# A change to a kernel

A Trainium2 kernel in raw Bass. Each change is traced through the code before it is run; then its result is given, and at the end why.

## The inputs

From the reference program:

~~~python
D_MODEL = 1024
BATCH = 1
SEQ = 256
DEPTH = 2
N_MIXERS = 4
GRID_W = 64
CONV_K = 5
NORM_EPS = 1e-6
GDN_HEADS = 8
GDN_DK = 128
GDN_DV = 128
GDN_CHUNK = 64
GDN_QK = GDN_HEADS * GDN_DK
GDN_V = GDN_HEADS * GDN_DV
GDN_CONV_CH = 2 * GDN_QK + GDN_V
GDN_IN = GDN_CONV_CH + GDN_V + 4 * GDN_HEADS
SSD_INNER = 2 * D_MODEL
SSD_HEADDIM = 64
SSD_HEADS = SSD_INNER // SSD_HEADDIM
SSD_GROUPS = 4
SSD_STATE = 128
SSD_CHUNK = 64
SSD_BC = SSD_GROUPS * SSD_STATE
SSD_CONV_CH = SSD_INNER + 2 * SSD_BC
SSD_IN = SSD_INNER + SSD_CONV_CH + 2 * SSD_HEADS
SWA_HEADS = 16
SWA_KV_HEADS = 4
SWA_HEADDIM = 64
SWA_WINDOW = 128
SWA_IN = (SWA_HEADS + 2 * SWA_KV_HEADS) * SWA_HEADDIM
SWA_OUT = SWA_HEADS * SWA_HEADDIM
ROPE_THETA = 10000.0
NA_HEADS = 16
NA_HEADDIM = 64
NA_ROWS = 8
NA_COLS = 16
NA_WIDTH = NA_HEADS * NA_HEADDIM
NA_IN = 3 * NA_WIDTH
PEER_HEADS = 8
PEER_NKEYS = 128
PEER_EXPERTS = PEER_NKEYS * PEER_NKEYS
PEER_QDIM = 256
PEER_HALF = PEER_QDIM // 2
PEER_TOPK = 16
~~~

The reference program's inputs, by name, type and shape:

~~~text
x: float32 [1, 256, 1024]
norm_mix: float32 [2, 1024]
norm_ffn: float32 [2, 1024]
norm_final: float32 [1024]
gdn_w_in: float32 [1, 1024, 4128]
gdn_conv: float32 [1, 5, 3072]
gdn_a_log: float32 [1, 2, 8]
gdn_dt_bias: float32 [1, 2, 8]
gdn_norm: float32 [1, 128]
gdn_w_out: float32 [1, 1024, 1024]
ssd_w_in: float32 [1, 1024, 5184]
ssd_conv: float32 [1, 5, 3072]
ssd_conv_b: float32 [1, 3072]
ssd_a_log: float32 [1, 2, 32]
ssd_dt_bias: float32 [1, 2, 32]
ssd_d: float32 [1, 32]
ssd_norm: float32 [1, 2048]
ssd_w_out: float32 [1, 2048, 1024]
swa_w_in: float32 [0, 1024, 1536]
swa_sink: float32 [0, 16]
swa_w_out: float32 [0, 1024, 1024]
na_w_in: float32 [0, 1024, 3072]
na_rpb: float32 [0, 16, 15, 31]
na_w_out: float32 [0, 1024, 1024]
peer_w_q: float32 [2, 1024, 2048]
peer_keys: float32 [2, 8, 2, 128, 128]
peer_u: float32 [2, 16384, 1024]
peer_v: float32 [2, 16384, 1024]
~~~

## The kernel

This version passes the check below. Parts that the changes do not touch are left out, as marked.

~~~python
from contextlib import ExitStack
import numpy as np
import concourse.bass as bass
from concourse import mybir
F32 = mybir.dt.float32
F32R = mybir.dt.float32r
U32 = mybir.dt.uint32
ALU = mybir.AluOpType
ACT = mybir.ActivationFunctionType
AX = mybir.AxisListType
P = 128
D = 1024
KD = D // P
T = 256
NT = T // P
EPS = 1e-6
TAPS = 5
GH = 8
GC = 3 * GH
GSYS = 2 * GH * NT
GPAIR = GH * NT
GB = GPAIR // 4
LEVELS = 7
SH = 32
SP_ = 64
SG = 4
SR = SH // SG
SI = SH * SP_
SX = SI // P
SC = SX + 2 * SG
PH = 8
HP = 2 * PH
TOPK = 16
NEG = -3.0e38
# ... lines 35 to 40 stand in the diff
    j, i = np.arange(P)[:, None], np.arange(P)[None, :]
    rows = [j == i, j <= i, j >= i, np.ones((P, P)), np.broadcast_to(i, (P, P))]
    levels = [(i // (1 << level)) ^ 1 == j // (1 << level) for level in range(LEVELS)]
    return [np.stack([np.asarray(r, np.float32) for r in m], axis=1) for m in (rows, levels)]
C_EYE, C_UPI, C_LOI, C_ONE, C_IOTA, C_ALL = range(6)
def weight_stream(a):
    order = []
    order += [(("gq", m), a["gdn_qkv"][m]) for m in range(GC)]
    for hf in range(2):
        order += [(("gz", hf, k), a["gdn_z"][hf, k]) for k in range(KD // 2)]
    order += [(("go", k), a["gdn_out"][k]) for k in range(GH)]
    tables = []
    def peer(lyr):
        run = [(("pq", lyr, m), a["peer_wq"][lyr, m]) for m in range(HP)]
        tables.append(len(order) + len(run))
        return run + [None] * (2 * P)
    order += peer(0)
    order += [(("sx", m), a["ssd_xbc"][m]) for m in range(SC)]
    for nb in range(SG):
        order += [(("sz", nb, k), a["ssd_z"][nb, k]) for k in range(KD // 2)]
    order += [(("so", k), a["ssd_out"][k]) for k in range(SX)]
    order += peer(1)
    return order, {o[0]: n for n, o in enumerate(order) if o is not None}, tables
def hybrid_encoder(nc, a, out):
    order, at, tables = weight_stream(a)
    ctx = ExitStack()
    with ctx:
        def sb(name, shape, dt=F32):
            return ctx.enter_context(nc.sbuf_tensor(name, shape, dt))
        def sem(name):
            return ctx.enter_context(nc.semaphore(name))
        PS = [ctx.enter_context(nc.psum_tensor(f"bank{i}", [P, 512], F32)) for i in range(8)]
        def cutter(tensor, size):
            at_column = [0]
            def take(*shape, dt=None):
                n = int(np.prod(shape))
                v = tensor[:, at_column[0]:at_column[0] + n]
                at_column[0] += n
# ... lines 79 to 85 left out
            take.at = at_column
# ... lines 87 to 91 left out
        def turned(i):
            return 0 if i % 2 else 4
        x_sb = sb("x_sb", [P, NT, D])
        hT = [sb("hT_" + s, [P, KD, T], F32R) for s in ("hi", "lo")]
        ring = sb("ring", [P, RING, D])
        w_part = [sb("w_" + s, [P, SPLIT, D // 2], F32R) for s in ("hi", "lo")]
        p_ag = [sb("p_ag_" + s, [P, 2, T], F32R) for s in ("hi", "lo")]
        const = sb("const", [P, C_ALL, P])
# ... lines 100 to 102 left out
        h_tok = arena[:, 14336:14336 + NT * D].rearrange("p (t d) -> p t d", t=NT)
        h_junk = arena[:, 18432:18432 + D]
        last_gain = ring[:, 0, :]
        ident = const[:, C_EYE, :]
        upper = const[:, C_UPI, :]
        lower = const[:, C_LOI, :]
        ones = const[:, C_ONE, :]
        iota = const[:, C_IOTA, :]
        tiny = cutter(small, 1660)
        norm_w = tiny(4, KD)
        n_ss = tiny(2, NT)
        n_ms, n_root, n_inv, n_new, n_rstd, n_idle = (tiny(NT) for _ in range(6))
# ... lines 115 to 129 left out
        g_siluz = take(NT, D)
# ... lines 131 to 174 left out
        s_tok = take(NT, SI)
        s_siluz = take(NT, SI)
        s_y = take(NT, SI)
        s_skip = take(NT, SI)
        s_CB = take(SG, NT, 2, P)
        s_gain = take(SI)
        s_acc = s_gain[:, 0:4 * T].rearrange("p (s w) -> p s w", s=4)
        s_E = take(2, NT, 3, P)
        s_M = take(2, NT, 2, P)
        s_junk = take(512)
        take = cutter(arena, P * T)
        take(EARLY * T)
        p_qT = take(HP, T)
        p_s = take(NT, HP, P)
        p_cand = take(NT * PH, TOPK * TOPK)
        p_kT = flat(p_cand, "h k")[:, 0:HP * P].rearrange("p (h k) -> p h k", h=HP)
        p_hot = flat(p_qT, "h t").rearrange("p (h k) -> p h k", h=NT * PH)
        p_top = take(NT, HP, TOPK)
        p_idx = take(NT, HP, TOPK, dt=U32)
        p_idxf = take(NT, HP, TOPK)
        p_best = take(NT * PH, TOPK)
        p_pos = take(NT * PH, TOPK, dt=U32)
        p_ab = take(2, NT * PH, TOPK, dt=U32)
        p_abf = take(2, NT * PH, TOPK)
        p_sum, p_rsum = take(NT * PH), take(NT * PH)
        p_key = take(2, NT * PH, TOPK)
        p_gate = take(NT * PH, TOPK)
        p_live = 3 * NT * PH * TOPK
        p_live_end = take.at[0]
        p_map = arena[:, :].rearrange("p (i t) -> p i t", i=P)
        take = cutter(work, 2304)
        p_T = take(3, T)
        p_A = take(8, P)
        p_B = [flat(v[:, :, :], "s t").rearrange("p (s d) -> p s d", s=4) for v in p_ag]
        p_minus = g_scratch[:, 0:T]
        p_minus_key = g_scratch[:, T:2 * T]
        p_act = take(2, T)
        row = [flat(p_ag[0][i * SH:(i + 1) * SH, :, :], "s t") for i in range(2)]
# ... lines 213 to 219 stand in the diff
        hi_ready, lo_ready = sem("hi_ready"), sem("lo_ready")
        half_used = sem("half_used")
        dve_chain = sem("dve_chain")
        n_sq, n_mean, n_rooted, n_h, n_hTps, n_hT = (sem("n_" + s) for s in (
            "squares", "mean", "root", "h", "hT_psum", "hT"))
        row_hi, row_lo, picks, n_hTlo, oT_lo, keys_loaded, s_wg_loaded = sem("row_hi"), sem("row_lo"), sem("picks"), sem("n_hT_lo"), sem("oT_lo"), sem("keys_loaded"), sem("s_wg_loaded")
        x_added = sem("x_added")
        oT_psum, oT_ready, o_ready = sem("oT_psum"), sem("oT_ready"), sem("o_ready")
        SEM = {s: sem(s) for s in (
            "g_wg_hi g_wg_lo g_lg_ps g_lg_sb s_wg_hi s_wg_lo s_lg_ps s_lg_sb g_zraw g_beta_sum g_gate_ps g_zs g_centred g_conved g_silued g_gateb g_gact g_gexp g_gg g_betas g_cum g_cumsb g_exps "
            "g_tokps g_toksb g_sqsum g_mean g_root g_qk g_backps g_backsb g_bc g_minus g_E g_kq g_Ah g_A g_P g_mask g_Yps g_Y "
            "g_Zps g_TT g_eye g_XT g_Xps g_X g_kS g_U0 g_vn0 g_S1ps g_S1 g_RQ g_v1 g_int g_U1 g_vn1 g_Ops g_O g_osum g_omean g_oroot g_gz "
            "s_gate_ps s_gateb s_gexp s_yg s_zs s_centred s_conved s_silued s_gact s_da s_cum s_cumsb s_nac s_tokps s_toksb s_skip "
            "s_cbps s_cb s_bc s_floor s_logdt masked s_zraw s_e s_sum s_m s_yps s_y s_ss s_mean s_root "
            "p_q p_sps p_s p_ex p_exd p_key p_Tps p_Tsb p_hot p_hotS p_hotB p_dist p_mapps p_mul p_gelu p_gated p_ag_hi p_ag "
            "finished stored").split()}
        N_SMALL = 11
# ... lines 237 to 243 stand in the diff
                sp.dma_start(ring[:, n % RING, :], order[n][1]).then_inc(landed[n % RING], 16)
            def load_tables(lyr):
                n0 = tables[lyr]
                U, V = a["peer_u"][lyr], a["peer_v"][lyr]
                def one(k, table, i, it=0, tiles=0):
                    sp.wait_ge(lo_ready, it * 8 + 2 * (n0 + k - RING + 1))
                    src = table[bass.ds(it * tiles + i, 1)].rearrange("a p c -> p (a c)") if tiles else table[i]
                    sp.dma_start(ring[:, (n0 + k) % RING, :], src).then_inc(landed[(n0 + k) % RING], 16)
                for base, table in ((0, U), (P, V)):
                    with sp.Fori(0, P // 4) as it:
                        for q in range(4):
                            one(base + q, table, q, it, 4)
            n = 0
            while n < len(order):
                if order[n] is None:
                    load_tables(0 if n == tables[0] else 1)
                    n += 2 * P
                else:
                    load_unit(n)
# ... lines 263 to 271 stand in the diff
                return pe.matmul(o, w, r, start=first, stop=last)
            def part_mm(o, w, r, first, last):
                mm(o, w(0), r(0), first, False)
                mm(o, w(0), r(1), False, False)
                return mm(o, w(1), r(0), False, last)
            def half(n, hf, it=0, step=0):
# ... lines 278 to 283 stand in the diff
                        for t in range(NT):
                            k = 2 * b + kk
                            last = pe.transpose(PS[turned(i) + b][:, (2 * kk + t) * P:(2 * kk + t + 1) * P],
                                                h_tok[:, t, k * P:(k + 1) * P], ident)
                    last.then_inc(n_hTps, 1)
            def await_h(fresh, k):
                if fresh is not None:
                    pe.wait_ge(n_hTlo, KD * fresh + k + 1)
            def by_token(name, bank, first, end):
                for q in range(first, end):
                    for kk in range(2):
                        k = 2 * q + kk
                        s = half(at[(*name, q)], kk)
                        for t in range(NT):
                            last = part_mm(PS[bank + t][:, :], lambda p: hT[p][:, k, t * P:(t + 1) * P],
                                           lambda p: w_part[p][:, s, :], k == 0, k == KD - 1)
                        last.then_inc(half_used, 1)
            def columns(o, n, it=0, step=0, fresh=None):
                for hf in range(2):
                    s = half(n, hf, it, step)
                    for kk in range(KD // 2):
                        k = KD // 2 * hf + kk
                        await_h(fresh, k)
                        last = part_mm(o, lambda p: w_part[p][:, s, kk * P:(kk + 1) * P],
                                       lambda p: hT[p][:, k, :], k == 0, k == KD - 1)
                    last.then_inc(half_used, 1)
            def rows_of(n, src, first, last_one, it=0, step=0):
                for hf in range(2):
                    s = half(n, hf, it, step)
                    for t in range(NT):
                        last = part_mm(PS[4 + 2 * t + hf][:, :], lambda p: src(p, t),
                                       lambda p: w_part[p][:, s, :], first, last_one)
                    last.then_inc(half_used, 1)
            def by_channel(name, bank, fresh=None):
                columns(PS[bank][:, 0:T], at[name], fresh=fresh)
            def out_row(name, k, tiles):
                rows_of(at[(name, k)], lambda p, t: hT[p][:, k % KD, t * P:(t + 1) * P], k == 0, k == tiles - 1)
            def spread_row(bank, h):
                mm(bank[:, :], pick[:, h:h + 1].to_broadcast([P, P]), s_row[:, :], True, False)
                both = mask[:, 0:4 * P].rearrange("p (d o i) -> p d o i", d=2, o=2)[:, :, 0:1, :].to_broadcast([P, 2, NT, P])
                return mm(bank[:, :].rearrange("p (d c i) -> p d c i", d=2, c=NT), mask[:, 3 * P:4 * P], both, False, True)
            def gate_logits(wg, n):
                for k in range(KD):
                    last = part_mm(PS[3][0:n, 0:T], lambda p: wg[p][:, k, :], lambda p: hT[p][:, k, :], k == 0, k == KD - 1)
                return last
            def turn_logits(lg, n):
                for t in range(NT):
                    last = pe.transpose(PS[3][:, T + t * n:T + (t + 1) * n], lg[0:n, t * P:(t + 1) * P], ident[0:n, 0:n])
                return last
            def gdn():
                def turn_tok(gi):
# ... lines 335 to 337 left out
                    for t in range(NT):
                        for e in range(2):
                            last = pe.transpose(PS[4 + gi % 3][:, (2 * t + e) * P:(2 * t + e + 1) * P],
                                                g_feat[:, 2 * gi + e, t * P:(t + 1) * P], ident)
# ... lines 342 to 369 left out
                for gi in range(GH):
# ... lines 371 to 375 left out
                    for e in range(2):
                        for t in range(NT):
                            last = pe.transpose(PS[4 + gi % 4][:, (2 * e + t) * P:(2 * e + t + 1) * P],
                                                g_tok[:, t, 2 * gi + e, :], ident)
# ... lines 380 to 402 left out
                def x_step(n):
# ... lines 404 to 407 left out
                    for e in range(4):
                        last = pe.transpose(PS[4 + n % 2][:, e * P:(e + 1) * P], g_XT[:, 4 * b + e, :], ident)
# ... lines 410 to 420 left out
                def z_step(n):
                    level, b = divmod(n, GB)
# ... lines 423 to 478 left out
                for t in range(NT):
                    pe.wait_ge(o_ready, t + 1)
                    for b in range(4):
                        for kk in range(2):
                            last = pe.transpose(PS[b][:, (2 * kk + t) * P:(2 * kk + t + 1) * P],
                                                g_o[:, t * GH + 2 * b + kk, :], ident)
# ... lines 485 to 487 left out
                for k in range(GH):
                    out_row("go", k, GH)
            def ssd():
                def turn_tok(gi):
# ... lines 492 to 494 left out
                    for t in range(NT):
                        for e in range(2):
                            last = pe.transpose(PS[4 + gi % 3][:, (2 * t + e) * P:(2 * t + e + 1) * P],
                                                s_feat[:, 2 * gi + e, t * P:(t + 1) * P], ident)
# ... lines 499 to 514 left out
                for m in range(SC):
                    if m >= CONV_BANKS:
                        pe.wait_ge(SEM["s_conved"], m - CONV_BANKS + 1)
                    by_channel(("sx", m), m % CONV_BANKS, None if m else 2)
# ... lines 519 to 563 left out
                def gate_half(h):
# ... lines 565 to 568 left out
                    s = half(at[("sz", nb, q)], kk)
                    for t in range(NT):
                        last = part_mm(PS[6 + t][:, :], lambda p: hT[p][:, k, t * P:(t + 1) * P],
# ... lines 572 to 585 left out
                def turn_y(gi):
# ... lines 587 to 589 left out
                    for kk in range(2):
                        for t in range(NT):
                            k = 2 * gi + kk
                            last = pe.transpose(PS[gi % 4][:, (2 * kk + t) * P:(2 * kk + t + 1) * P],
                                                s_y[:, t, k * P:(k + 1) * P], ident)
# ... lines 595 to 597 left out
                for k in range(SX):
                    if k % 2 == 0:
                        pe.wait_ge(oT_lo, 4 + k // 2 + 1)
                    out_row("so", k, SX)
                    if k % 2 and k // 2 + 4 < SX // 2:
                        turn_y(k // 2 + 4)
            def route(lyr):
                for m in range(HP):
                    if m >= 2:
                        pe.wait_ge(SEM["p_q"], HP * lyr + m - 1)
                    by_channel(("pq", lyr, m), 4 + m % 2, None if m else 2 * lyr + 1)
# ... lines 609 to 625 left out
            def experts(lyr):
                n0 = tables[lyr]
# ... lines 628 to 633 left out
                mm(PS[7][:, T:T + P], ident, iota)
                for e in range(2):
                    for t in range(NT):
                        v = flat(p_key[:, e, t * PH:(t + 1) * PH, :], "h k")
                        pe.transpose(PS[6][:, e * T + t * P:e * T + (t + 1) * P], v, ident)
                for t in range(NT):
                    last = pe.transpose(PS[7][:, t * P:(t + 1) * P], flat(p_gate[:, t * PH:(t + 1) * PH, :], "h k"), ident)
# ... lines 641 to 684 left out
        def _(dve):
            chain = [0]
            def link(ins):
                chain[0] += 1
                ins.then_inc(dve_chain, 1)
# ... lines 690 to 700 left out
            def norm_stats(i):
                dve.wait_ge(n_sq, 2 * NT * (i + 1))
                dve.scalar_tensor_tensor(n_ms, n_ss[:, 0], EPS, n_ss[:, 1], ALU.add, ALU.add).then_inc(n_mean, 1)
# ... lines 704 to 706 left out
                link(dve.tensor_tensor(n_inv, n_inv, n_root, ALU.mult))
                link(dve.tensor_tensor(n_new, n_inv, n_root, ALU.mult))
                link(dve.scalar_tensor_tensor(n_rstd, n_new, 3.0, n_inv, ALU.subtract, ALU.mult))
            def norm(i):
                norm_stats(i)
                for b in range(4):
                    for t in range(NT):
                        c = slice(2 * b * P, 2 * (b + 1) * P)
                        dve.tensor_scalar(h_tok[:, t, c], x_sb[:, t, c], n_rstd[:, t:t + 1], -0.5, ALU.mult, ALU.mult).then_inc(n_h, 1)
                for k in range(KD):
                    if k % 2 == 0:
                        dve.wait_ge(n_hT, KD * i + k + 2)
                    dve.scalar_tensor_tensor(hT[1][:, k, :], PS[turned(i) + k // 2][:, (k % 2) * T:(k % 2 + 1) * T], norm_w[:, i, k:k + 1],
                                             hT[0][:, k, :].bitcast(F32), ALU.mult, ALU.subtract).then_inc(n_hTlo, 1)
# ... lines 721 to 723 left out
            def rest_of_oT(base, gi):
                dve.wait_ge(oT_ready, base + gi + 1)
                b = gi % 4
                dve.tensor_tensor(hT[1][:, 2 * b:2 * b + 2, :], PS[b][:, :].rearrange("p (e t) -> p e t", e=2),
                                  hT[0][:, 2 * b:2 * b + 2, :].bitcast(F32), ALU.subtract).then_inc(oT_lo, 1)
            def rest_of_unit(n, it=0, step=0):
                for hf in range(2):
                    rest_of_half(n, hf, it, step)
            def rest_of_half(n, hf, it=0, step=0):
                dve.wait_ge(hi_ready, it * step + (2 * n + hf + 1))
                s = (2 * n + hf) % SPLIT
                dve.tensor_tensor(w_part[1][:, s, :], ring[:, n % RING, hf * 512:(hf + 1) * 512],
                                  w_part[0][:, s, :].bitcast(F32), ALU.subtract).then_inc(lo_ready, 1)
            def residual(last_unit):
                for hf in range(2):
                    dve.wait_ge(half_used, 2 * last_unit + hf + 1)
                    for t in range(NT):
                        v = x_sb[:, t, hf * 512:(hf + 1) * 512]
                        dve.tensor_tensor(v, PS[4 + 2 * t + hf][:, :], v, ALU.add).then_inc(x_added, 1)
            def make_mask():
# ... lines 744 to 746 left out
                dve.tensor_copy(mask[:, 3 * P:4 * P], ident).then_inc(SEM["masked"], 1)
            def conv(m, acc, taps, centred, conved):
                dve.wait_ge(centred, m + 1)
                bank = PS[m % CONV_BANKS]
                for j in (0, 1, 3, 4):
# ... lines 752 to 754 left out
                    ins = dve.scalar_tensor_tensor(o, bank[:, lo + s:hi + s], taps[:, m, j:j + 1], o, ALU.mult, ALU.add)
                    if j < TAPS - 1:
                        link(ins)
                    else:
                        ins.then_inc(conved, 1)
            def gdn():
# ... lines 761 to 774 left out
                dve.wait_ge(small_loaded, 16 * N_SMALL)
# ... lines 776 to 780 left out
                for m in range(GC):
# ... lines 782 to 796 left out
                    if m == 7:
                        dve.tensor_scalar(p_ag[0][:, 1, :], flat(const[:, 0:2, :], "m i"), 0.0, None, ALU.mult)
# ... lines 799 to 831 left out
                def mask_y(n):
                    level, b = divmod(n, GB)
# ... lines 834 to 836 left out
                def extend(n):
                    level, b = divmod(n, GB)
# ... lines 839 to 903 left out
                residual(at[("go", GH - 1)])
            def ssd():
# ... lines 906 to 958 left out
                def gate_out(g):
                    dve.wait_ge(half_used, 2 * (at[("sz", g, 3)] + 1))
                    for t in range(NT):
                        dve.tensor_copy(s_siluz[:, t, g * 512:(g + 1) * 512], PS[6 + t][:, :]).then_inc(SEM["s_zraw"], 1)
                def gate_rest(h):
                    rest_of_half(at[("sz", 0, 0)] + h // 2 + 2, h % 2)
                dve.wait_ge(lo_ready, 2 * at[("sz", 0, 2)])
# ... lines 966 to 982 left out
                dve.wait_ge(gain_loaded, 16)
# ... lines 984 to 990 left out
                residual(at[("so", SX - 1)])
# ... lines 992 to 1001 left out
            def route(lyr):
# ... lines 1003 to 1028 left out
                lane = const[:, C_IOTA, 0:TOPK].rearrange("p (o q k) -> p o q k", o=1, q=1)
# ... lines 1030 to 1078 left out
                        if not last or q < 3:
                            one_hots(it, q + 1, first)
                        if isinstance(it, int):
                            weigh_hidden(EARLY + 4 * it + q)
                        else:
                            weigh_hidden(EARLY + q, it)
                one_hots(0, 0, True)
                maps_and_hidden(0, True)
                with dve.Fori(1, T // 16 - 1) as it:
                    maps_and_hidden(it)
                maps_and_hidden(T // 16 - 1, last=True)
                weigh_maps(T // 16, -1)
            def experts(lyr):
                n0 = tables[lyr]
                n1, n3 = n0 + P, n0 + 2 * P
                def link_in_loop(ins, it, tiles, count):
                    ins.then_inc(SEM["p_ag_hi"], 1)
                    dve.wait_ge(SEM["p_ag_hi"], it * tiles + (count + 1))
                def parts(i, it=0, tiles=0):
                    if tiles or i >= 2:
                        dve.wait_ge(half_used, it * 8 + 2 * (n1 + i - 1))
                    v = flat(p_map[:, bass.ds(it * tiles + i, 1), :], "i t") if tiles else p_map[:, i, :]
                    link_in_loop(dve.tensor_copy(p_ag[0][:, i % 2, :], v), it, tiles, P * lyr + i)
                    dve.tensor_tensor(p_ag[1][:, i % 2, :], v, p_ag[0][:, i % 2, :].bitcast(F32),
                                      ALU.subtract).then_inc(SEM["p_ag"], 1)
                dve.wait_ge(SEM["p_mul"], 64 * (lyr + 1))
                parts(0)
                parts(1)
                for i in range(EARLY + T // 4, P):
                    dve.wait_ge(SEM["p_gelu"], P * lyr + i + 1)
                    dve.tensor_tensor(p_map[:, i, :], p_act[:, i % 2, :], p_map[:, i, :], ALU.mult).then_inc(SEM["p_gated"], 1)
                dve.wait_ge(SEM["p_gated"], (P - EARLY) * (lyr + 1))
                dve.wait_ge(lo_ready, 2 * (n1 + 2))
                with dve.Fori(0, P // 4 - 1) as it:
                    for i in range(4):
                        rest_of_unit(n1 + i + 2, it, 8)
                        parts(i + 2, it, 4)
                for i in range(P - 4, P - 2):
# ... lines 1117 to 1123 stand in the diff
            route(0)
            experts(0)
            norm(2)
            ssd()
            norm(3)
            route(1)
            experts(1)
            norm_stats(4)
# ... lines 1132 to 1139 stand in the diff
                return act.activation(o, i, ACT.Copy, scale=scale)
            def split_half(n, hf, it=0, step=0):
                if n >= len(order):
                    return
                if hf == 0:
                    act.wait_ge(landed[n % RING], it * (step * 16 // (2 * RING)) + 16 * (n // RING + 1))
                if 2 * n + hf >= SPLIT:
                    act.wait_ge(half_used, it * step + (2 * n + hf + 1 - SPLIT))
                copy(w_part[0][:, (2 * n + hf) % SPLIT, :], ring[:, n % RING, hf * 512:(hf + 1) * 512]).then_inc(hi_ready, 1)
            def split(n, it=0, step=0):
# ... lines 1150 to 1171 stand in the diff
                if i == 0:
                    split(0)
                    split(1)
                    act.wait_ge(const_loaded, 32)
                for k in range(KD):
                    act.wait_ge(n_hTps, 4 * i + k // 2 + 1)
                    copy(hT[0][:, k, :], PS[turned(i) + k // 2][:, (k % 2) * T:(k % 2 + 1) * T], norm_w[:, i, k:k + 1]).then_inc(n_hT, 1)
            def rows_out(heads):
                copy(row[0][0:heads, :], PS[7][0:heads, :]).then_inc(row_hi, 1)
                copy(pick[0:SH, :], const[0:SH, C_EYE, 0:SH]).then_inc(picks, 1)
                copy(pick[SH:2 * SH, :], const[SH:2 * SH, C_EYE, SH:2 * SH]).then_inc(picks, 1)
                copy(pick[2 * SH:P, :], const[2 * SH:P, C_EYE, 0:SH]).then_inc(picks, 1)
            def softplus_tail(ab, exps, n):
                act.wait_ge(exps, n)
                return act.activation(ab, ab, ACT.Ln, bias=1.0)
            def gdn():
                def gate_exps():
                    act.wait_ge(SEM["g_gateb"], 1)
                    logits = PS[3][:, T:T + 64].rearrange("p (t c) -> p t c", t=NT)
                    act.activation(g_beta, logits[:, :, 16:32], ACT.Exp, scale=-1.0).then_inc(SEM["g_betas"], 1)
                    act.activation(g_nega, g_alog, ACT.Exp)
                    act.activation(g_ab, g_ab, ACT.Exp).then_inc(SEM["g_gexp"], 1)
                def z_out(hf, bank):
                    act.wait_ge(half_used, 2 * (at[("gz", hf, 3)] + 1))
                    for t in range(NT):
                        copy(g_siluz[:, t, hf * 512:(hf + 1) * 512], PS[bank + t][:, :]).then_inc(SEM["g_zraw"], 1)
                def silu(m):
                    act.wait_ge(SEM["g_conved"], m + 1)
                    act.activation(g_feat[:, m, :], g_acc[:, m % 4, :], ACT.Silu).then_inc(SEM["g_silued"], 1)
                act.wait_ge(small_loaded, 16 * N_SMALL)
                for m in range(GC):
                    split_half(at[("gq", m)] + 2, 0)
                    act.wait_ge(half_used, 2 * (at[("gq", m)] + 1))
                    copy(g_acc[:, m % 4, :], PS[m % CONV_BANKS][:, 0:T], g_conv[:, m, 2:3]).then_inc(SEM["g_centred"], 1)
                    split_half(at[("gq", m)] + 2, 1)
                    if m:
                        silu(m - 1)
                    if m in (1, 2, 4, 6):
                        s = slice((m - 1 if m < 3 else m // 2) * 8, (m if m < 3 else m // 2 + 1) * 8)
                        copy(g_TT[:, s, :], const[:, C_EYE:C_EYE + 1, :].to_broadcast([P, 8, P])).then_inc(SEM["g_eye"], 1)
# ... lines 1212 to 1217 left out
                    if m >= 7 and m % 2 and (m - 7) // 2 < GH:
# ... lines 1219 to 1222 left out
                        for t in range(NT):
                            for e in range(2):
                                last = act.activation(h_junk[:, (2 * t + e) * P:(2 * t + e + 1) * P], g_tok[:, t, 2 * gi + e, :],
                                                      ACT.Square, accum_out=g_ss[:, t, 2 * gi + e:2 * gi + e + 1])
                        last.then_inc(SEM["g_sqsum"], 1)
                silu(GC - 1)
                z = at[("gz", 0, 0)]
                split(z + 2)
                act.wait_ge(SEM["g_mean"], 1)
                act.activation(g_root, g_ms, ACT.Sqrt).then_inc(SEM["g_root"], 1)
# ... lines 1233 to 1253 left out
                def pick_xt(n):
                    level, b = divmod(n, GB)
# ... lines 1256 to 1277 left out
                for t in range(NT):
                    for s in range(t * GH, (t + 1) * GH):
                        if s % 4 == 0:
                            act.wait_ge(SEM["g_O"], s // 4 + 1)
                        last = act.activation(g_sq[:, s, :], g_o[:, s, :], ACT.Square, accum_out=g_ss[:, 0, s:s + 1])
# ... lines 1283 to 1285 left out
                    act.activation(g_root[:, 0, s], g_ms[:, 0, s], ACT.Sqrt).then_inc(SEM["g_oroot"], 1)
                for b in range(4):
                    act.wait_ge(oT_psum, b + 1)
                    copy(hT[0][:, 2 * b:2 * b + 2, :], PS[b][:, :].rearrange("p (e t) -> p e t", e=2)).then_inc(oT_ready, 1)
                for k in range(GH - 1):
                    split(at[("go", k)] + 2)
            def ssd():
# ... lines 1293 to 1295 left out
                for m in range(SC):
                    split_half(at[("sx", m)] + 2, 0)
                    act.wait_ge(half_used, 2 * (at[("sx", m)] + 1))
                    copy(s_acc[:, m % 4, :], PS[m % CONV_BANKS][:, 0:T], s_conv[:, m, 2:3]).then_inc(SEM["s_centred"], 1)
                    split_half(at[("sx", m)] + 2, 1)
# ... lines 1301 to 1316 left out
                def group_gate(g):
                    for t in range(NT):
# ... lines 1319 to 1322 left out
                        else:
                            act.wait_ge(half_used, 2 * (at[("sz", g, 3)] + 1))
                            act.activation(v, PS[6 + t][:, :], ACT.Silu).then_inc(SEM["s_zs"], 1)
                def group_squares(g):
                    for t in range(NT):
                        act.wait_ge(SEM["s_yg"], 2 * g + t + 1)
                        act.activation(s_junk, s_y[:, t, g * 512:(g + 1) * 512], ACT.Square,
                                       accum_out=s_ss[:, t, g:g + 1]).then_inc(SEM["s_ss"], 1)
                        act.wait_ge(SEM["s_ss"], 2 * g + t + 1)
                for h in range(SH):
# ... lines 1333 to 1341 left out
                    split_half(at[("sz", 0, 0)] + h // 2 + 2, h % 2)
# ... lines 1343 to 1347 left out
                act.activation(n_idle, n_root, ACT.Sqrt)
                group_squares(SG - 1)
                act.wait_ge(SEM["s_mean"], 1)
                act.activation(s_root, s_ms, ACT.Sqrt).then_inc(SEM["s_root"], 1)
                def y_out(gi):
                    act.wait_ge(oT_psum, 4 + gi + 1)
                    b = gi % 4
                    copy(hT[0][:, 2 * b:2 * b + 2, :], PS[b][:, :].rearrange("p (e t) -> p e t", e=2)).then_inc(oT_ready, 1)
                for gi in range(4):
                    y_out(gi)
                for k in range(SX):
                    if k < SX - 1:
                        split(at[("so", k)] + 2)
                    if k % 2 and k // 2 + 4 < SX // 2:
                        y_out(k // 2 + 4)
            def route(lyr):
                for m in range(HP):
                    split_half(at[("pq", lyr, m)] + 2, 0)
                    act.wait_ge(half_used, 2 * (at[("pq", lyr, m)] + 1))
                    copy(p_qT[:, m, :], PS[4 + m % 2][:, 0:T]).then_inc(SEM["p_q"], 1)
                    split_half(at[("pq", lyr, m)] + 2, 1)
# ... lines 1369 to 1372 left out
            def experts(lyr):
                n0 = tables[lyr]
# ... lines 1375 to 1398 left out
                def weighed_rows(it, q, first=False):
# ... lines 1400 to 1406 left out
                    for e in range(2):
                        tok = bass.ds(it * 16 + (4 * q + 2 + e), 1)
                        row = p_A[:, 4 * (q % 2) + 2 + e, :]
                        act.activation(row, row, ACT.Relu, bias=p_T[:, 2, tok], scale=p_minus[:, tok]).then_inc(SEM["p_hotS"], 1)
# ... lines 1411 to 1428 left out
                        split(n1 + i + 2, it, 8)
                for i in range(P - 4, P - 1):
                    split(n1 + i + 2)
            act.dma_start(const[:, :, :], a["const"]).then_inc(const_loaded, 16)
            act.dma_start(norm_w, a["norms"]).then_inc(const_loaded, 16)
            norm(0)
            gdn()
            norm(1)
            route(0)
            experts(0)
            norm(2)
            ssd()
            norm(3)
            route(1)
            experts(1)
            norm_squares(4)
        @block.gpsimd
        def _(pool):
            def rows(v, n):
                return v.rearrange("p (o c) -> p o c", o=1).to_broadcast([v.shape[0], n, v.shape[1]])
            def wide(v, n):
                return v.rearrange("p (a o) -> p a o", o=1).to_broadcast([v.shape[0], v.shape[1], n])
            loads = [(levels, a["levels"]), (g_conv, a["gdn_conv"]), (g_wg, a["gdn_gates"]),
                     (g_bias, a["gdn_dt_bias"].partition_broadcast(P)), (g_alog, a["gdn_a_log"].partition_broadcast(P)),
                     (g_gain[:, 0, :], a["gdn_norm"].partition_broadcast(P)),
                     (s_conv, a["ssd_conv"]), (s_cbias, a["ssd_conv_b"]),
                     (s_bias, a["ssd_dt_bias"].partition_broadcast(P)), (s_alog, a["ssd_a_log"].partition_broadcast(P)),
                     (s_D, a["ssd_d"].partition_broadcast(P))]
            assert len(loads) == N_SMALL
            for o, i in loads:
                pool.dma_start(o, i).then_inc(small_loaded, 16)
            def rest_of_unit(n, it=0, step=0):
                for hf in range(2):
                    pool.wait_ge(hi_ready, it * step + (2 * n + hf + 1))
                    s = (2 * n + hf) % SPLIT
                    pool.tensor_tensor(w_part[1][:, s, :], ring[:, n % RING, hf * 512:(hf + 1) * 512],
                                       w_part[0][:, s, :].bitcast(F32), ALU.subtract).then_inc(lo_ready, 1)
            def rest_of_units(first, end):
# ... lines 1467 to 1473 stand in the diff
            def load_keys(lyr):
                pool.wait_ge(x_added, 8 * lyr + 4)
                pool.dma_start(p_kT, a["peer_kT"][lyr]).then_inc(keys_loaded, 16)
            def split_gates(wg, parts, hi, lo):
                pool.tensor_copy(parts[0], wg).then_inc(hi, 1)
                pool.wait_ge(hi, 1)
                pool.tensor_tensor(parts[1], wg, parts[0].bitcast(F32), ALU.subtract).then_inc(lo, 1)
            pool.wait_ge(small_loaded, 16 * N_SMALL)
            split_gates(g_wg, g_wgs, SEM["g_wg_hi"], SEM["g_wg_lo"])
            rest_of_units(0, at[("go", 2)])
            for b in range(GB):
                pool.wait_ge(SEM["g_Ah"], 2 * (b + 1))
                s = slice(4 * b, 4 * b + 4)
                pool.tensor_tensor(g_AP[:, s, :], g_AP[:, s, :], g_Af[:, s, :], ALU.add).then_inc(SEM["g_A"], 1)
                pool.wait_ge(SEM["g_A"], b + 1)
                pool.tensor_tensor(g_Af[:, s, :], g_AP[:, s, :], rows(levels[:, 0, :], 4), ALU.mult).then_inc(SEM["g_mask"], 1)
            pool.wait_ge(SEM["g_TT"], GB)
            pool.wait_ge(SEM["g_U0"], 1)
            for q4 in range(4):
                d, h0 = q4 // 2, 4 * (q4 % 2)
                pool.tensor_tensor(g_kS[:, 4 * q4:4 * q4 + 4, :], g_tok[:, d, GH + h0:GH + h0 + 4, :],
                                   wide(g_wx[:, d, d * GH + h0:d * GH + h0 + 4], P), ALU.mult).then_inc(SEM["g_kS"], 1)
            for t in range(NT):
# ... lines 1497 to 1512 stand in the diff
            pool.dma_start(s_gain, a["ssd_norm"].partition_broadcast(P)).then_inc(gain_loaded, 16)
            pool.wait_ge(SEM["s_toksb"], SX // 2)
            def skip(g):
                for t in range(NT):
                    v = slice(g * 512, (g + 1) * 512)
                    pool.tensor_tensor(s_skip[:, t, v].rearrange("p (h d) -> p h d", h=SR),
                                       s_tok[:, t, v].rearrange("p (h d) -> p h d", h=SR),
                                       wide(s_D[:, g * SR:(g + 1) * SR], SP_), ALU.mult).then_inc(SEM["s_skip"], 1)
            for h in range(SH):
                pool.wait_ge(SEM["s_e"], h + 1)
                e = s_E[:, h % 2]
                pool.tensor_tensor(e[:, :, 0, :], e[:, :, 0, :], e[:, :, 2, :], ALU.add).then_inc(SEM["s_sum"], 1)
                if h % SR == 1:
                    skip(h // SR)
                if h > SR and h % SR == 4:
                    g = h // SR - 1
                    pool.wait_ge(SEM["s_y"], 2 * (g + 1))
                    for t in range(NT):
                        pool.wait_ge(SEM["s_zs"], 2 * g + t + 1)
# ... lines 1532 to 1538 stand in the diff
    c = np.ascontiguousarray
    def by_token(w):
        n = w.shape[1] // 512
        return c(w.reshape(KD // 2, 2, P, n, 512).transpose(3, 0, 2, 1, 4).reshape(n, KD // 2, P, D))
    def by_channel(w):
        n = w.shape[1] // P
        return c(w.reshape(KD, P, n, P).transpose(2, 1, 0, 3).reshape(n, P, D))
    def gates(w):
        return c(w.reshape(KD, P, -1).transpose(1, 0, 2))
    def taps(w):
        return c(w.reshape(TAPS, -1, P).transpose(2, 1, 0))
    masks, levels = host_constants()
    g, s = i["gdn_w_in"][0], i["ssd_w_in"][0]
    qkv, ch = GC * P, SC * P
    return {
        "x": c(i["x"][0].reshape(NT, P, D).transpose(1, 0, 2)),
        "const": masks, "levels": levels.astype(np.float16),
        "norms": c(np.stack([i["norm_mix"][0], i["norm_ffn"][0], i["norm_mix"][1], i["norm_ffn"][1]])
                   .reshape(4, KD, P).transpose(2, 0, 1)),
        "norm_final": i["norm_final"],
        "gdn_qkv": by_channel(g[:, :qkv]), "gdn_z": by_token(g[:, qkv:qkv + D]), "gdn_gates": gates(g[:, qkv + D:]),
        "gdn_conv": taps(i["gdn_conv"][0]), "gdn_a_log": c(i["gdn_a_log"][0].reshape(-1)),
        "gdn_dt_bias": c(i["gdn_dt_bias"][0].reshape(-1)), "gdn_norm": c(i["gdn_norm"][0]),
        "gdn_out": c(i["gdn_w_out"][0].reshape(GH, P, D)),
        "ssd_z": by_token(s[:, :SI]), "ssd_xbc": by_channel(s[:, SI:SI + ch]), "ssd_gates": gates(s[:, SI + ch:]),
        "ssd_conv": taps(i["ssd_conv"][0]), "ssd_conv_b": c(i["ssd_conv_b"][0].reshape(SC, P).T),
        "ssd_a_log": c(i["ssd_a_log"][0].reshape(-1)), "ssd_dt_bias": c(i["ssd_dt_bias"][0].reshape(-1)),
        "ssd_d": c(i["ssd_d"][0]), "ssd_norm": c(i["ssd_norm"][0]), "ssd_out": c(i["ssd_w_out"][0].reshape(SX, P, D)),
        "peer_wq": np.stack([by_channel(i["peer_w_q"][n]) for n in range(2)]),
        "peer_kT": c(i["peer_keys"].reshape(2, HP, P, P).transpose(0, 3, 1, 2)),
        "peer_u": c(i["peer_u"].reshape(2, P, P, KD, P).transpose(0, 1, 4, 3, 2).reshape(2, P, P, D)),
        "peer_v": c(i["peer_v"].reshape(2, P, P, D)),
    }
def kernel(**inputs):
    import concourse.bacc as _bacc
    from concourse.bass_utils import run_bass_kernel_spmd as _run
    arrays = layout({k: np.asarray(v) for k, v in inputs.items()})
    nc = _bacc.Bacc("TRN2", target_bir_lowering=False, num_devices=1)
    a = {k: nc.dram_tensor(f"in_{k}", v.shape, mybir.dt.from_np(v.dtype), kind="ExternalInput").ap()
         for k, v in arrays.items()}
    out = nc.dram_tensor("out", (P, NT, D), F32, kind="ExternalOutput").ap()
# ... lines 1580 to 1582 left out
    return np.ascontiguousarray(got.transpose(1, 0, 2)).reshape(1, T, D)
~~~

## The check

Each version is built for the chip and then run in the instruction-level simulator with its race detector on. The run must end, and the outputs must be finite and agree with the reference within bounds. A version can fail by a data race, a semaphore race, a deadlock, NaN or inf, wrong values, a read of memory that it has not written, or a refusal by the build. The simulator fills memory that was never written with NaN and refuses most reads of bytes that still belong to an earlier tile.

## Change 1, to the kernel above

~~~diff
--- before.py
+++ after.py
@@ -35,6 +35,7 @@
 RING = 4
 SPLIT = 4
 EARLY = 56
+KEEP_WARM = 18
 EXP_AT, TURN_AT = 36, 48
 CONV_BANKS = 3
 def host_constants():
@@ -213,7 +214,8 @@
         pick = sb("pick", [P, SH], F32R)[:, :]
         s_row = flat(p_ag[0][:, :, :], "s t")
         mask = flat(p_ag[1][:, :, :], "s t")
-        x_loaded, small_loaded, gain_loaded = sem("x_loaded"), sem("small_loaded"), sem("gain_loaded")
+        x_loaded, small_loaded, gain_loaded = [sem(f"x{t}_loaded") for t in range(NT)], sem("small_loaded"), sem("gain_loaded")
+        root_primed = sem("root_primed")
         const_loaded = sem("const_loaded")
         last_gain_loaded = sem("last_gain_loaded")
         landed = [sem(f"unit_landed{i}") for i in range(RING)]
@@ -237,7 +239,8 @@
         block = ctx.enter_context(nc.Block())
         @block.sync
         def _(sp):
-            sp.dma_start(x_sb[:, :, :], a["x"]).then_inc(x_loaded, 16)
+            for t in range(NT):
+                sp.dma_start(x_sb[:, t, :], a["x"][:, t, :]).then_inc(x_loaded[t], 16)
             def load_unit(n):
                 if n >= RING:
                     sp.wait_ge(lo_ready, 2 * (n - RING + 1))
@@ -263,9 +266,10 @@
                     n += 1
             sp.wait_ge(half_used, 2 * len(order))
             sp.dma_start(last_gain, a["norm_final"].partition_broadcast(P)).then_inc(last_gain_loaded, 16)
-            sp.wait_ge(SEM["finished"], 1)
-            sp.dma_start(out, x_sb[:, :, :]).then_inc(SEM["stored"], 16)
-            sp.wait_ge(SEM["stored"], 16)
+            for t in range(NT):
+                sp.wait_ge(SEM["finished"], t + 1)
+                sp.dma_start(out[:, t, :], x_sb[:, t, :]).then_inc(SEM["stored"], 16)
+            sp.wait_ge(SEM["stored"], 16 * NT)
         @block.tensor
         def _(pe):
             def mm(o, w, r, first=True, last=True):
@@ -278,6 +282,11 @@
                 pe.wait_ge(lo_ready, it * step + (2 * n + hf + 1))
                 return (2 * n + hf) % SPLIT
             def turn_h(i):
+                for e in range(KEEP_WARM if i else 3):
+                    if i:
+                        mm(PS[3][:, :], hT[0][:, 0, 0:P], hT[0][:, 0:2, :])
+                    else:
+                        mm(PS[3][:, :], ident, const[:, 0:4, :])
                 for b in range(4):
                     pe.wait_ge(n_h, 8 * i + 2 * (b + 1))
                     for kk in range(2):
@@ -1117,7 +1126,9 @@
                     rest_of_unit(n1 + i + 2)
                     parts(i + 2)
                 residual(n3 - 1)
-            dve.wait_ge(x_loaded, 16)
+            dve.memset(n_root, 1.0).then_inc(root_primed, 1)
+            for t in range(NT):
+                dve.wait_ge(x_loaded[t], 16)
             norm(0)
             gdn()
             norm(1)
@@ -1132,8 +1143,8 @@
             link(dve.tensor_scalar(n_rstd, n_rstd, -0.5, None, ALU.mult))
             dve.wait_ge(last_gain_loaded, 16)
             for t in range(NT):
-                ins = dve.scalar_tensor_tensor(x_sb[:, t, :], x_sb[:, t, :], n_rstd[:, t:t + 1], last_gain, ALU.mult, ALU.mult)
-            ins.then_inc(SEM["finished"], 1)
+                dve.scalar_tensor_tensor(x_sb[:, t, :], x_sb[:, t, :], n_rstd[:, t:t + 1], last_gain, ALU.mult, ALU.mult
+                                         ).then_inc(SEM["finished"], 1)
         @block.scalar
         def _(act):
             def copy(o, i, scale=1.0):
@@ -1150,22 +1161,22 @@
                 for hf in range(2):
                     split_half(n, hf, it, step)
             def norm_squares(i):
-                if i:
-                    act.activation(n_idle, n_root, ACT.Sqrt)
-                for hf in range(2):
-                    for t in range(NT):
-                        if i:
-                            act.wait_ge(x_added, 4 * (i - 1) + 2 * hf + t + 1)
-                        part = 2 * hf + t
-                        act.activation(h_junk[:, (part % 2) * 512:(part % 2 + 1) * 512], x_sb[:, t, hf * 512:(hf + 1) * 512], ACT.Square,
-                                       scale=D ** -0.5, accum_out=n_ss[:, hf, t:t + 1]).then_inc(n_sq, 1)
-                        if part >= 1:
-                            act.wait_ge(n_sq, 4 * i + part)
+                if not i:
+                    act.wait_ge(root_primed, 1)
+                act.activation(n_idle, n_root, ACT.Sqrt)
+                for part in range(4):
+                    hf, t = divmod(part, 2) if i else (part % 2, part // 2)
+                    if i:
+                        act.wait_ge(x_added, 4 * (i - 1) + part + 1)
+                    else:
+                        act.wait_ge(x_loaded[t], 16)
+                    act.activation(h_junk[:, (part % 2) * 512:(part % 2 + 1) * 512], x_sb[:, t, hf * 512:(hf + 1) * 512], ACT.Square,
+                                   scale=D ** -0.5, accum_out=n_ss[:, hf, t:t + 1]).then_inc(n_sq, 1)
+                    if part >= 1:
+                        act.wait_ge(n_sq, 4 * i + part)
                 act.wait_ge(n_mean, i + 1)
                 act.activation(n_root, n_ms, ACT.Sqrt).then_inc(n_rooted, 1)
             def norm(i):
-                if i == 0:
-                    act.wait_ge(x_loaded, 16)
                 norm_squares(i)
                 if i:
                     split(at[(None, ("pq", 0, 0), ("sx", 0), ("pq", 1, 0))[i]] + 1)
@@ -1467,7 +1478,8 @@
                 for n in range(first, end):
                     rest_of_unit(n)
             def early_experts(lyr, start):
-                rest_of_units(start + 2, tables[lyr] + 2)
+                pool.wait_ge(n_h, 16 * (lyr + 1))
+                rest_of_units(start + 1, tables[lyr] + 2)
                 with pool.Fori(0, P // 4) as it:
                     for q in range(4):
                         rest_of_unit(tables[lyr] + 2 + q, it, 8)
@@ -1497,16 +1509,17 @@
                 pool.wait_ge(SEM["g_zs"], t + 1)
                 v = g_siluz[:, t, :].rearrange("p (h d) -> p h d", h=GH)
                 pool.tensor_tensor(v, v, rows(g_gain[:, 0, :], GH), ALU.mult).then_inc(SEM["g_gz"], 1)
-            rest_of_units(at[("go", 2)], at[("pq", 0, 0)] + 2)
+            rest_of_units(at[("go", 2)], at[("pq", 0, 0)] + 1)
             load_keys(0)
             early_experts(0, at[("pq", 0, 0)])
             pool.wait_ge(SEM["p_mul"], 64)
             pool.dma_start(s_wg, a["ssd_gates"]).then_inc(s_wg_loaded, 16)
             pool.wait_ge(lo_ready, 2 * at[("sx", 0)])
-            rest_of_units(at[("sx", 0)], at[("sx", 2)])
+            rest_of_units(at[("sx", 0)], at[("sx", 1)])
+            pool.wait_ge(n_h, 24)
+            rest_of_units(at[("sx", 1)], at[("sx", 2)])
             pool.wait_ge(s_wg_loaded, 16)
             pool.wait_ge(half_used, 2 * at[("sx", 0)])
-            pool.wait_ge(n_h, 24)
             split_gates(s_wg, s_wgs, SEM["s_wg_hi"], SEM["s_wg_lo"])
             rest_of_units(at[("sx", 2)], at[("sz", 0, 2)])
             pool.wait_ge(SEM["s_silued"], SC)
@@ -1532,7 +1545,7 @@
                         v = s_y[:, t, g * 512:(g + 1) * 512]
                         pool.tensor_tensor(v, v, s_siluz[:, t, g * 512:(g + 1) * 512], ALU.mult).then_inc(SEM["s_yg"], 1)
             pool.wait_ge(lo_ready, 2 * at[("so", 2)])
-            rest_of_units(at[("so", 2)], at[("pq", 1, 0)] + 2)
+            rest_of_units(at[("so", 2)], at[("pq", 1, 0)] + 1)
             load_keys(1)
             early_experts(1, at[("pq", 1, 0)])
 def layout(i):
~~~

### Trace

1. The diff, in order.
 - `KEEP_WARM = 18`: a constant.
 - `x_loaded` becomes a list of `NT`=2 semaphores, and `root_primed` is new.
 - SP loads `x_sb[:, t, :]` in two DMAs and stores `out[:, t, :]` in two, on `finished` and `stored`.
 - `turn_h`: 3 or 18 extra matmuls into `PS[3]`, reading `const[:, 0:4, :]` or `hT[0][:, 0:2, :]`.
 - DVE: memset of `n_root`, waits on both x semaphores, and `finished` incremented per tile.
 - ACT `norm_squares`: a Sqrt on `n_root` also for i=0, a flattened part loop, and the x wait moved inside.
 - Pool: new waits on `n_h`, and unit ranges ending or splitting one unit earlier (pq, sx, so).

2. Input loads. Tile 0 increments `x_loaded[0]` by 16 and tile 1 increments `x_loaded[1]` by 16. Each semaphore has one DMA, so 16 means landed. ACT for i=0 has parts 0,1,2,3 giving (hf,t) = (0,0),(1,0),(0,1),(1,1), each after `x_loaded[t]`. DVE waits for both before `norm(0)`. All four columns `n_ss[:, hf, t]` are written. Ordered.

3. Part loop for i≥1. `divmod(part, 2)` gives hf=part//2 and t=part%2, so the threshold 4(i-1)+part+1 equals the old 4(i-1)+2hf+t+1. `residual` increments `x_added` in the order hf, t, so part 2 of i=1 waits for 3, which is hf=1, t=0. `h_junk` halves alternate. After part p the engine waits for `n_sq` ≥ 4i+p, so parts up to p-1 are complete before part p+1 reuses a half. DVE needs 4(i+1): four increments per norm. Counts hold.

4. Does the Sqrt for i=0 read unwritten memory? `dve.memset(n_root, 1.0).then_inc(root_primed, 1)` precedes every DVE wait, and ACT waits for `root_primed` ≥ 1 before `act.activation(n_idle, n_root, ACT.Sqrt)`. The later `n_root` write is by ACT itself, after that wait, so the memset is ordered before it too. `n_idle` is only a sink in the printed lines. A constant 1.0 gives a finite root. Closed.

5. Keep-warm at i=0: is `const` loaded when `mm(PS[3][:, :], ident, const[:, 0:4, :])` runs? PE's `const_loaded` wait is in no printed line. The old `turn_h(0)` transposed with `ident` after only `n_h`, and the `n_h` chain (x load, squares, root, DVE multiply) never passes through `const_loaded`, since ACT waits for it only after `norm_squares(0)`. The body of `turn_h` holds no other wait, so the passing version must wait on PE before calling it. One DMA fills all of `const`, including blocks 0 to 3 (eye, upper, lower, ones). The block being written by the same DMA as `ident`, the wait that covers one covers the other. The call site itself is left out.

6. Legality of these matmuls. Moving size is 4×128=512 fp32, or 2×256=512 F32R, one 2 KiB bank, with 128 stationary columns and both operands of one dtype each time. The output is fp32 in PSUM. The moving operand is 3-D while the output is 2-D; the counts agree at 512. Whether the builder insists on equal ranks is not settled by a printed line: `spread_row` rearranges its output to match a 4-D operand, while `rearrange`-free 2-D uses show nothing. The Trainium skill's "TensorE: Matmul & The Clock Gate" limits the moving operand to 128×512 and gives no rank rule. This is a residual risk only.

7. `PS[3]` readers when the extra matmuls write it.
 - i=0: nothing has used the bank; the transposes go to banks 4 to 7.
 - i=1: bank 3 last held the transposed `g_o`. ACT copies it (`oT_ready`), DVE reads it after that (`oT_lo`), and `out_row("go", k)` multiplies both parts of `hT`, so PE is past both reads. `residual` reads banks 4 to 7 only.
 - i=2: PE has consumed all 128 `p_ag` pairs, and DVE made the later ones after `p_gated` and `p_mul`, hence after the hidden and map reads. Rows accumulate in 4 to 7.
 - i=3: y transposes with gi=7 used bank 3; at k=14 PE waits for `oT_lo` ≥ 4+7+1=12, the last one.
 No bank conflict follows. The real transposes of i=1 and 3 overwrite bank 3 from the same engine; per the Trainium skill's "TensorE: Matmul & The Clock Gate", matmuls complete in program order.

8. `hT[0]` as operand. At i≥1 it holds the last layer's hi part, written by ACT and already awaited through `oT_lo` or `n_hTlo`. The next writer is ACT's `copy(hT[0][:, k, :], ...)` after `n_hTps` ≥ 4i+1. That increment sits on a transpose behind the 18 matmuls. Write after read is ordered, and bank 3's content is discarded: the next user starts fresh. For i=2 that user is `gate_logits`, with `k == 0` as start.

9. Pool at layer 0. Old: `rest_of_units` through pq1, then keys. New: through pq0, `load_keys(0)`, wait `n_h` ≥ 16, then from pq1. Ranges stay contiguous, so no unit is skipped or doubled: end `+1`, start `+1`. `n_h` counts 8 per norm: 8, 16, 24, 32, and the waits 16·(lyr+1) are 16 and 32. Could it deadlock? `n_h`=16 needs ACT's `norm_squares(1)` and DVE's `norm(1)`. These need `x_added` from `residual(go7)`, hence lo parts through go7, done by then. ACT's `split(pq1)` needs pq1 landed, i.e. `lo_ready` ≥ 2(pq1-3), covered by go5, and `half_used` through go7. PE's pq0 needs only pq0's lo part. Nothing before `n_h`=16 needs pq1's lo part.

10. The earlier `load_keys` loses a wait: Pool formerly waited for hi of pq1, which ACT issues after `norm_squares(1)`. Does the DMA hit what ACT still uses? Arena offsets: `p_qT` 14336 to 18432, `p_s` to 22528, then `p_cand`, so `p_kT` is 22528 to 24576. `h_tok` is 14336 to 16384 and `h_junk` 18432 to 19456: disjoint. For older mixer data there, ACT's last gdn work is `split(go6 + 2)`=pq0, whose hi Pool still awaits. DVE's and PE's work precedes `x_added`=4. For layer 1 the wait is 12, and ACT's last ssd split is so14+2=pq0. Still ordered.

11. Pool at sx. sx0, wait `n_h` ≥ 24, sx1, then gates. The `n_h` wait still precedes `split_gates`. DVE's `norm(2)` needs `residual(n3 - 1)` and ACT's squares, neither needing sx0's or sx1's lo part. ACT's `split(sx1)` needs only experts' uses. No cycle.

12. Output. DVE increments `finished` per tile in its FIFO order; SP stores tile 0 after 1 while DVE writes the disjoint tile 1. `stored` is awaited only at 32, the full total, so the warning in "DMA: Bandwidth & Descriptors" about partial counts of shared semaphores does not bite. Two semaphores are added to roughly 150.

13. No fault follows from the printed lines. The riskiest new access is the early `const[:, 0:4, :]` read, closed by inference from the old transpose's need for `ident`, next to the 18 writes of `PS[3]`, closed by `pe.wait_ge(oT_lo, 4 + k // 2 + 1)` and its counterparts. The forecast is a pass, with the 3-D moving operand as the main residual doubt.

Verdict before the run: it passes the check (chance of passing: 88 in 100).

### Result

The version passed the check. It also gave the right result on a Trainium2 chip.

## Why change 1 passed

A near version failed with a data race:

~~~text
PsumBankConflict: PSUM bank conflict (core 0): DVE READ(bank7) and the earlier PE WRITE(bank7) both use PSUM bank 7, partitions 0-31, and nothing orders them: the earlier instruction is PE instruction #6706 and engine DVE is only synchronized with PE instructions through #6688.
Prior Instruction I-3948 :  PE Matmult out=[dt.float32@bank7_set:[[512, 128], [1, 512]]] in=[dt.float32r@hT_hi_set:[[2048, 128], [1, 512]], dt.float32r@hT_hi_set:[[2048, 128], [1, 128]]] start_tensor_calc=True stop_tensor_calc=True tile_size=(128, 128) tile_position=(0, 0) 
[cut]
~~~

From that version to this one:

~~~diff
--- before.py
+++ after.py
@@ -285,7 +285,7 @@
                 for e in range(KEEP_WARM if i else 3):
                     if i:
-                        mm(PS[turned(i) + 3][:, :], hT[0][:, 0, 0:P], hT[0][:, 0:2, :])
+                        mm(PS[3][:, :], hT[0][:, 0, 0:P], hT[0][:, 0:2, :])
                     else:
-                        mm(PS[turned(i) + 3][:, :], ident, const[:, 0:4, :])
+                        mm(PS[3][:, :], ident, const[:, 0:4, :])
                 for b in range(4):
                     pe.wait_ge(n_h, 8 * i + 2 * (b + 1))
@@ -1516,8 +1516,9 @@
             pool.dma_start(s_wg, a["ssd_gates"]).then_inc(s_wg_loaded, 16)
             pool.wait_ge(lo_ready, 2 * at[("sx", 0)])
-            rest_of_units(at[("sx", 0)], at[("sx", 2)])
+            rest_of_units(at[("sx", 0)], at[("sx", 1)])
+            pool.wait_ge(n_h, 24)
+            rest_of_units(at[("sx", 1)], at[("sx", 2)])
             pool.wait_ge(s_wg_loaded, 16)
             pool.wait_ge(half_used, 2 * at[("sx", 0)])
-            pool.wait_ge(n_h, 24)
             split_gates(s_wg, s_wgs, SEM["s_wg_hi"], SEM["s_wg_lo"])
             rest_of_units(at[("sx", 2)], at[("sz", 0, 2)])
~~~

The risky place is `turn_h(2)`. It issues 18 matmuls before its first `pe.wait_ge(n_h, ...)`, so nothing holds them behind DVE's reads of the finished layer. `rows_of` accumulates into `PS[4 + 2 * t + hf]`, banks 4 to 7, and `residual` reads them once `half_used` shows the last unit done. PE does not wait for those reads. The line that keeps this right is `mm(PS[3][:, :], hT[0][:, 0, 0:P], hT[0][:, 0:2, :])`: bank 3 is outside the set that `residual` reads.

The near version wrote `PS[turned(i) + 3]`. `turned(2)` is 4, which gives bank 7, the bank read at t=1, hf=1. The message shows a float32r matmul from `hT_hi` with 512 and 128 columns into bank 7, with start and stop both set. That is a keep-warm matmul with nonzero i, hence i=2. DVE was synchronized through #6688 and the write is #6706, 18 instructions later, equal to `KEEP_WARM`. The reader is likely `residual(n3 - 1)`. For odd i both versions use bank 3, and at i=0 no earlier bank 7 reader exists.

The rule comes from the message and the Trainium skill's PSUM page: two engines' accesses to one bank and quadrant must be ordered.

The trace in hindsight. Step 7 decided it: bank 3 readers are finished or awaited, and `residual` reads banks 4 to 7 only. The result settles step 6's doubt about a 3-D moving operand with a 2-D output: the build accepts it, and the message prints such an operand as one run of 512. It also bears out step 5's inference that PE has waited for `const`; that wait is in left-out lines. Step 7's account of bank 3 at i=2 and step 8's claim about its next user, `gate_logits`, rest partly on left-out lines too. The bank 7 alternative was not tried in the trace, though step 7 holds the fact that rules it out.

To carry over. When filler matmuls are added ahead of an engine's next wait, list which PSUM banks another engine may still be reading at that moment, for each value of the call's index, and check that the target bank is outside them.
